# A change to a kernel

A Trainium2 kernel in raw Bass. Each change is traced through the code before it is run; then its result is given, and at the end why.

## The inputs

From the reference program:

~~~python
D_MODEL = 2048
BATCH = 1
SEQ = 256
DEPTH = 1
DEC_BATCH = 8
DEC_SEQ = 16
PAST_LEN = 128
CHUNK = 64
HEAD_DIM = 128
FOX_HEADS = 8
FOX_WIDTH = FOX_HEADS * HEAD_DIM
GDN_HEADS = 8
GDN_DK = 128
GDN_DV = 128
GDN_QK_WIDTH = GDN_HEADS * GDN_DK
GDN_V_WIDTH = GDN_HEADS * GDN_DV
GDN_CONV_CH = 2 * GDN_QK_WIDTH + GDN_V_WIDTH
CONV_W = 4
MIX_WIDTH = FOX_WIDTH + GDN_V_WIDTH
IN_SPLITS = (FOX_WIDTH, FOX_WIDTH, FOX_WIDTH, FOX_HEADS,
             GDN_QK_WIDTH, GDN_QK_WIDTH, GDN_V_WIDTH, GDN_HEADS, GDN_HEADS, GDN_V_WIDTH)
IN_COLS = sum(IN_SPLITS)
QBLK = 128
D_FF = ((8 * D_MODEL + 3 * 256 - 1) // (3 * 256)) * 256
DEEPNORM_ALPHA = (2 * DEPTH) ** 0.25
DEEPNORM_BETA = (8 * DEPTH) ** -0.25
FGATE_BIAS_MEAN = 2.0
DT_MIN = 0.001
DT_MAX = 0.1
LN_EPS = 1e-5
RMS_EPS = 1e-6
L2_EPS = 1e-6
kernel_name = 'hybrid_fox_gdn_streaming_encoder_step'
~~~

The reference program's inputs, by name, type and shape:

~~~text
x_prompt: float32 [1, 256, 2048]
x_sample: float32 [8, 16, 2048]
cache_fox_k: float32 [1, 8, 128, 8, 128]
cache_fox_v: float32 [1, 8, 128, 8, 128]
cache_fox_logf: float32 [1, 8, 128, 8]
state_gdn: float32 [1, 8, 8, 128, 128]
state_gdn_conv: float32 [1, 8, 3, 3072]
ln_in_g: float32 [2048]
ln_in_b: float32 [2048]
w_in: float32 [1, 2048, 7192]
fox_f_bias: float32 [1, 8]
fox_norm_w: float32 [1, 128]
gdn_conv_w: float32 [1, 4, 3072]
gdn_a_log: float32 [1, 8]
gdn_dt_bias: float32 [1, 8]
gdn_norm_w: float32 [1, 128]
w_out: float32 [1, 2048, 2048]
ln_mix_g: float32 [1, 2048]
ln_mix_b: float32 [1, 2048]
ffn_w_gate: float32 [1, 2048, 5632]
ffn_w_up: float32 [1, 2048, 5632]
ffn_w_down: float32 [1, 5632, 2048]
ln_ffn_g: float32 [1, 2048]
ln_ffn_b: float32 [1, 2048]
~~~

## The kernel

This version passes the check below. Parts that the changes do not touch are left out, as marked.

~~~python
from contextlib import ExitStack
import numpy as np
import concourse.bass as bass
from concourse import mybir
F32 = mybir.dt.float32
F32R = mybir.dt.float32r
I32 = mybir.dt.int32
ALU = mybir.AluOpType
ACT = mybir.ActivationFunctionType
AX = mybir.AxisListType.X
P = 128
D = 2048
TT = 3
TOK = TT * P
HEADS = 8
# ... lines 16 to 19 left out
KD = D // P
CW = 512
RAW = 8
RING = 4
A_ACT, A_DVE = 3, 3
LAG = 3
SLOTS = 3
SEG = TOK // NQ
TAP = 4
ALPHA = 2.0 ** 0.25
NEG = -1.0e30
SCALE = HD ** -0.5
FQ, FK, FV, FF = 0, 1024, 2048, 3072
GQ, GA, GZ = 3080, 6152, 6168
NP_IN = KD
G_FOX = 0
G_GDN = G_FOX + HEADS * NP_IN
G_OUT_FOX = G_GDN + HEADS * NP_IN
# ... lines 38 to 43 stand in the diff
NP_DN = (FB[0] * CW // P, FB[1] * CW // P)
G_DN0 = G_UP0 + FB[0] * 2 * NP_IN
G_UP1 = G_DN0 + NCB * NP_DN[0]
G_DN1 = G_UP1 + FB[1] * 2 * NP_IN
G_END = G_DN1 + NCB * NP_DN[1]
C_ID, C_ONE, C_LP, C_LS, C_UP, C_US = (P * n for n in range(6))
C_MP = 6 * P
C_MS = C_MP + 2 * P
C_LV = C_MS + 2 * P
LEVELS = 7
F_OWN = 14
G_OWN = 32
# ... lines 56 to 79 left out
class Course:
    def __init__(self, program):
        self.program, self.at = program, next(program)
    def upto(self, slot):
        while self.at is not None and (slot is None or self.at <= slot):
            self.at = next(self.program, None)
def encoder_layer(nc, x_prompt, x_sample, cache_k, cache_v, cache_logf, state_gdn, state_conv, ln_in_g, ln_in_b,
# ... lines 87 to 91 left out
    top = ExitStack()
    def sem(name):
        if name not in sems:
            sems[name] = top.enter_context(nc.semaphore(name))
        return sems[name]
# ... lines 97 to 102 left out
        return sem(next(name for name, steps in GATE_STEPS.items() if step in steps))
    def gate_count(step):
        return next(steps.index(step) + 1 for steps in GATE_STEPS.values() if step in steps)
    def pool_wait(pool, event, value):
        pool.wait_ge(event, value)
        pool.sem_inc(sem("pool_waited"), 1)
    def sb(ctx, name, shape, dt=F32):
        return ctx.enter_context(nc.sbuf_tensor(name, shape, dt))
    with top:
        cw = sb(top, "cw", [P, TAP * 24])
        x_res = sb(top, "x_res", [P, TT, D])
        aT_hi = sb(top, "aT_hi", [P, KD, TOK], F32R)
        aT_lo = sb(top, "aT_lo", [P, KD, TOK], F32R)
        raw = sb(top, "raw", [P, RAW, CW])
        w_hi = sb(top, "w_hi", [P, RING, CW], F32R)
        w_lo = sb(top, "w_lo", [P, RING, CW], F32R)
        cn = sb(top, "cn", [P, NC])
        bank = [top.enter_context(nc.psum_tensor(f"bank{n}", [P, 512], F32)) for n in range(8)]
        halves = raw[:].rearrange("p a c -> p (a c)")
        gb_last = (halves[:, 0:D], halves[:, D:2 * D])
        ident, ones = cn[:, C_ID:C_ID + P], cn[:, C_ONE:C_ONE + P]
        stats = sb(top, "stats", [P, TT, D // 512, 6])
        moments = sb(top, "moments", [P, TT, 2])
        rstd = sb(top, "rstd", [P, TT])
# ... lines 127 to 132 stand in the diff
            if not first:
                sp.wait_ge(sem("w_split"), g - RAW + 1)
            for dst, src in parts:
                sp.dma_start(dst, src).then_inc(sem(f"w_loaded{slot}"), 16)
        def dmas_of(g):
            return 2 if g < G_OUT_FOX + A_ACT else 1
        def plain_parts(w, row, c0, slot, dmas=1):
            part = CW // dmas
            return [(raw[:, slot, c:c + part], w[bass.ds(row, P), bass.ds(c0 + c, part)]) for c in range(0, CW, part)]
        def head_columns(row, c0, parts, h):
            return w_in[row:row + P, c0:c0 + parts * HEADS * HD].rearrange("p (a h c) -> p a h c", a=parts, c=HD)[:, :, h, :]
        def fox_parts(h, n, slot):
# ... lines 145 to 149 left out
        def landed(g0, n, i, per):
            def total(g):
                return 16 * sum(dmas_of(q) for q in range(g % RAW, g + 1, RAW))
            first = total(g0 + n)
            return first + (total(g0 + n + per) - first) * i if per else first
        def split_act(act, g0, n, i=0, per=0):
            g = g0 + n
            act.wait_ge(sem(f"w_loaded{g % RAW}"), landed(g0, n, i, per))
            if g >= RING:
                act.wait_ge(sem("w_used"), g + per * i - RING + 1)
            nc.scalar.activation(w_hi[:, g % RING], raw[:, g % RAW], ACT.Copy).then_inc(sem("w_high"), 1)
        def split_dve(dve, g0, n, i=0, per=0):
            g = g0 + n
            dve.wait_ge(sem("w_high"), g + per * i + 1)
# ... lines 164 to 173 stand in the diff
                    for j, (l, r) in enumerate(((hi, w_hi), (hi, w_lo), (lo, w_hi))):
                        last = nc.tensor.matmul(acc[t][:, 0:width], l[:, k0 + n, t * P:(t + 1) * P],
                                                r[:, g % RING, 0:width], start=(n == 0 and j == 0),
                                                stop=(n == pieces - 1 and j == 2))
                    if t == TT - 1:
                        last.then_inc(sem("w_used"), 1)
                    elif n == pieces - 1:
                        last.then_inc(sem(name + "_done"), 1)
                    if between is not None:
# ... lines 183 to 188 stand in the diff
            else:
                eng.wait_ge(sem("w_used"), g_end)
        def rsqrt(y, x, tmp, after):
            after(nc.vector.tensor_scalar(y.bitcast(I32), x.bitcast(I32), -0.5, float(0x5F3759DF), ALU.mult, ALU.add))
            for _ in range(3):
                after(nc.vector.tensor_tensor(tmp, y, y, ALU.mult))
                after(nc.vector.scalar_tensor_tensor(out=tmp, in0=tmp, scalar=-0.5, in1=x, op0=ALU.mult,
                                                     op1=ALU.mult))
                after(nc.vector.scalar_tensor_tensor(out=y, in0=tmp, scalar=1.5, in1=y, op0=ALU.add, op1=ALU.mult))
        chain = [0]
        def link(dve, ins):
            chain[0] += 1
            ins.then_inc(sem("dve_chain"), 1)
            dve.wait_ge(sem("dve_chain"), chain[0])
        QUARTERS = D // CW
        ROUNDS = TT * QUARTERS
        def row_stats(t, q):
            return nc.vector.bn_stats(stats[:, t, bass.ds(q, 1), :].rearrange("p a b -> p (a b)"),
                                      x_res[:, t, bass.ds(q * CW, CW)])
        def moments_dve(dve, ts, after_stats=None):
            for t in ts:
                last = nc.vector.bn_aggr(moments[:, t, :], stats[:, t].rearrange("p a b -> p (a b)"))
            link(dve, last)
            s = slice(ts[0], ts[-1] + 1)
            link(dve, nc.vector.tensor_scalar(var[:, s], moments[:, s, 1], 1e-5, None, ALU.add))
            rsqrt(rstd[:, s], var[:, s], pol[:, s], lambda ins: link(dve, ins))
            nc.vector.scalar_tensor_tensor(out=shift[:, s], in0=moments[:, s, 0], scalar=-1.0, in1=rstd[:, s],
                                           op0=ALU.mult, op1=ALU.mult).then_inc(sem("ln_moments"), 1)
        def quarter(r):
            t, q = divmod(r, QUARTERS)
            return t, x_res[:, t, q * CW:(q + 1) * CW], slice(q * CW, (q + 1) * CW)
        def normalise_act(act, r, norm, moments_count):
            if moments_count is not None:
                act.wait_ge(sem("ln_moments"), moments_count)
            t, x, _ = quarter(r)
            nc.scalar.activation(x, x, ACT.Identity, scale=rstd[:, t:t + 1], bias=shift[:, t:t + 1])\
                .then_inc(sem("ln_unit"), 1)
        def scale_dve(dve, r, gb, norm):
            if r == 0:
                dve.wait_ge(sem("gb_in"), 32 * (norm + 1))
            dve.wait_ge(sem("ln_unit"), ROUNDS * norm + r + 1)
            _, x, c = quarter(r)
            nc.vector.tensor_tensor(x, x, gb[0][:, c], ALU.mult).then_inc(sem("ln_scaled"), 1)
        def shift_pool(pool, r, gb, norm):
            if r == 0:
                pool_wait(pool, sem("gb_in"), 32 * (norm + 1))
            pool_wait(pool, sem("ln_scaled"), ROUNDS * norm + r + 1)
            _, x, c = quarter(r)
            nc.gpsimd.tensor_tensor(x, x, gb[1][:, c], ALU.add).then_inc(sem("ln_done"), 1)
        def load_gb(eng, gb, g, b):
            eng.dma_start(gb[0], g.partition_broadcast(P)).then_inc(sem("gb_in"), 16)
            eng.dma_start(gb[1], b.partition_broadcast(P)).then_inc(sem("gb_in"), 16)
        def x_transpose_pe(pe, r, norm):
            t, k4 = divmod(r, KD // 4)
            pe.wait_ge(sem("ln_done"), ROUNDS * norm + r + 1)
            if r >= 2:
                pe.wait_ge(sem("x_low"), ROUNDS * norm + r - 1)
            for k in range(4):
                c = (k4 * 4 + k) * P
                last = nc.tensor.transpose(bank[6 + r % 2][:, k * P:(k + 1) * P], x_res[:, t, c:c + P], ident)
            last.then_inc(sem("x_ps"), 1)
# ... lines 250 to 253 left out
        def x_evac_act(act, r, norm):
            act.wait_ge(sem("x_ps"), ROUNDS * norm + r + 1)
            dst, src = x_evac(r, aT_hi)
            nc.scalar.activation(dst, src, ACT.Copy).then_inc(sem("x_high"), 1)
        def x_evac_dve(dve, r, norm):
            dve.wait_ge(sem("x_high"), ROUNDS * norm + r + 1)
            lo, src = x_evac(r, aT_lo)
            nc.vector.tensor_tensor(lo, src, x_evac(r, aT_hi)[0], ALU.subtract).then_inc(sem("x_low"), 1)
# ... lines 262 to 279 left out
        with mid:
            mixT_hi = sb(mid, "mixT_hi", [P, 2 * HEADS, TOK], F32R)
            mixT_lo = sb(mid, "mixT_lo", [P, 2 * HEADS, TOK], F32R)
            work_a = sb(mid, "work_a", [P, 3 * TOK + 3 * TT * HD])
            work_b = sb(mid, "work_b", [P, 2 * NB * HD])
            gb = (work_a[:, 0:D], work_b[:, 0:D])
# ... lines 286 to 300 left out
            with ExitStack() as ctx:
# ... lines 302 to 320 left out
                def gates_pe(pe):
                    yield 0
                    pe.wait_ge(sem("x_low"), ROUNDS)
# ... lines 324 to 367 left out
                def gates_act(act):
# ... lines 369 to 374 left out
                    nc.scalar.activation(gT[:], bank[3][0:24, 0:TOK], ACT.Copy).then_inc(gate_event("gT"), 1)
                    yield 20
                    act.wait_ge(gate_event("mag"), gate_count("mag"))
                    nc.scalar.activation(mag[:], mag[:], ACT.Exp, scale=-1.0).then_inc(gate_event("emag"), 1)
                    act.wait_ge(gate_event("emag"), gate_count("emag"))
                    nc.scalar.activation(mag[:], mag[:], ACT.Ln, bias=1.0).then_inc(gate_event("lnmag"), 1)
                    nc.scalar.activation(beta[:], gate[:, :, 16:24], ACT.Tanh, scale=0.5).then_inc(gate_event("tanhb"), 1)
# ... lines 382 to 387 left out
                def gates_dve(dve):
                    yield 0
                    dve.wait_ge(gate_event("wg_high"), gate_count("wg_high"))
                    nc.vector.tensor_tensor(wg_lo[:], wg[:], wg_hi[:], ALU.subtract).then_inc(gate_event("wg_low"), 1)
# ... lines 392 to 398 left out
                    bias = gbias[:].unsqueeze(1).broadcast_to([P, TT, 24])
# ... lines 400 to 439 left out
                def start_sp(sp):
                    sp.dma_start(x_res[:, 0, :], x_prompt[0, 0:P, :]).then_inc(sem("x_in0"), 16)
                    load_gb(sp, gb, ln_in_g, ln_in_b)
                    sp.dma_start(x_res[:, 1, :], x_prompt[0, P:2 * P, :]).then_inc(sem("x_in1"), 16)
                    sp.dma_start(x_res[:, 2, :], x_sample.rearrange("b s d -> (b s) d")).then_inc(sem("x_in2"), 16)
# ... lines 445 to 450 left out
                def start_pool(pool):
# ... lines 452 to 457 left out
                    pool_wait(pool, sem("bias_zero"), 1)
                    pool.dma_start(gbias[:, 0:8], fox_f_bias[0].partition_broadcast(P)).then_inc(sem("small"), 16)
                    pool.dma_start(gbias[:, 8:16], gdn_dt_bias[0].partition_broadcast(P)).then_inc(sem("small"), 16)
                    pool.dma_start(alog[:], gdn_a_log[0].partition_broadcast(P)).then_inc(sem("small"), 16)
# ... lines 462 to 472 left out
                    pool_wait(pool, gate_event("lf_ready"), gate_count("lf_ready"))
# ... lines 474 to 477 left out
                    pool_wait(pool, sem("lf_stored"), 32)
# ... lines 479 to 506 left out
                def start_pe(pe):
# ... lines 508 to 510 left out
                    gemm(pe, G_FOX, NP_IN, aT_hi, aT_lo, 0, 3 * HD, ACC, "acc", 0, first=True,
                         between=Course(gates_pe(pe)))
# ... lines 513 to 517 left out
            with ExitStack() as ctx:
# ... lines 519 to 543 left out
                def fox_pe(pe, h):
# ... lines 545 to 588 left out
                    nc.tensor.transpose(b7[:, 0:P], sc[:, 2, 0:P], ident).then_inc(sem("f_pT_ps1"), 1)
# ... lines 590 to 637 left out
                def fox_dve(dve, h):
# ... lines 639 to 652 left out
                    nc.vector.tensor_copy(kT, b4[:, 0:TOK]).then_inc(sem("f_kT"), 1)
                    W("f_row_ps")
                    nc.vector.tensor_tensor(fb[:, 0, :], b7[:, 0:P], cn[:, C_MP + P:C_MP + 2 * P], ALU.add)
                    nc.vector.tensor_tensor(fb[:, 1:5, :], tiles(b7[:, :], 4), tiles(cn[:, C_MP:C_MP + 4 * P], 4),
                                            ALU.add).then_inc(sem("f_fb"), 1)
# ... lines 658 to 697 left out
                    nc.vector.scalar_tensor_tensor(
                        out=mixT_lo[:, bass.ds(h, 1), :], in0=b3[:, 0:TOK].unsqueeze(1), scalar=nwf[:],
                        in1=mixT_hi[:, bass.ds(h, 1), :], op0=ALU.mult, op1=ALU.subtract).then_inc(sem("f_mix"), 1)
                    assert own[0] == F_OWN
                def fox_evac(act, h, t):
                    wait_acc(act, "acc", h, t, G_FOX + NP_IN * (h + 1))
# ... lines 704 to 706 left out
                    act.sem_inc(sem("acc_free"), 1)
                def gdn_evac(act, h, t):
                    wait_acc(act, "acc", HEADS + h, t, G_GDN + NP_IN * (h + 1))
                    nc.scalar.activation(gbuf[:, t, :], bank[t][:, :], ACT.Copy).then_inc(sem("g_buf"), 1)
                    act.wait_ge(sem("g_buf"), TT * h + t + 1)
                    act.sem_inc(sem("acc_free"), 1)
# ... lines 713 to 722 left out
                def fox_pool(pool):
# ... lines 724 to 726 left out
                    def store(h, last):
                        pool_wait(pool, sem("f_buf"), TT * (h + 1))
# ... lines 729 to 734 left out
                        if not last:
                            pool_wait(pool, sem("f_kcT_ps1"), h + 1)
                            load_cache(kc, cache_k, h + 1, "kc_in")
                            pool_wait(pool, sem("f_o_ps"), h + 1)
                            load_cache(vc, cache_v, h + 1, "vc_in")
                    pool_wait(pool, sem("ln_done"), ROUNDS)
# ... lines 741 to 745 left out
                    pool_wait(pool, sem("f_stored"), 64 * HEADS)
# ... lines 747 to 765 left out
            with ExitStack() as ctx:
# ... lines 767 to 779 left out
                qkdT = sb(ctx, "qkdT", [P, TT, P])
# ... lines 781 to 910 left out
                def gdn_act(act, h):
# ... lines 912 to 916 left out
                    for a in range(3):
# ... lines 918 to 921 left out
                        nc.scalar.activation(cv[:, a, :], cvb[a][:, 0:TOK], ACT.Copy,
                                             scale=cw[:, bass.ds((TAP - 1) * 24 + a * 8 + h, 1)])\
# ... lines 924 to 941 left out
                    nc.scalar.activation(qTn, b4[:, 0:TOK], ACT.Copy).then_inc(sem("g_qT"), 1)
# ... lines 943 to 951 left out
                    nc.scalar.activation(U[:], tiles(b5[:, 0:TOK]), ACT.Copy).then_inc(sem("g_U"), 1)
                    W("g_qkdT_ps")
                    nc.scalar.activation(qkdT[:], tiles(b3[:, 0:TOK]), ACT.Copy).then_inc(sem("g_qkdT"), 1)
# ... lines 955 to 961 left out
                    nc.scalar.activation(zg, gbuf[:, :, 3 * HD:], ACT.Tanh, scale=0.5).then_inc(sem("g_thz"), 1)
# ... lines 963 to 967 left out
                    nc.scalar.activation(mixT_hi[:, bass.ds(h + HEADS, 1), :], b6[:, 0:TOK].unsqueeze(1), ACT.Copy,
                                         scale=nwg2[:]).then_inc(sem("g_mix_hi"), 1)
                def gdn_dve(dve, h):
# ... lines 971 to 985 left out
                    for a in range(3):
# ... lines 987 to 989 left out
                        for r in range(TAP - 1):
                            w = cw[:, bass.ds(r * 24 + a * 8 + h, 1)]
                            ins = V.scalar_tensor_tensor(out=out, in0=ext[:, a, :, r:r + NQ], scalar=w, in1=out,
# ... lines 993 to 1018 left out
                    V.tensor_copy(kTn, b5[:, 0:TOK]).then_inc(sem("g_kT"), 1)
                    yield 21
                    W("g_dec_ps")
                    for t in range(TT):
                        m = C_MP if t < 2 else C_MS
                        ins = V.scalar_tensor_tensor(out=dec[:, t, :], in0=tl(b3, t), scalar=col(Gc, t),
# ... lines 1025 to 1027 left out
                    for t in range(TT):
                        ins = V.scalar_tensor_tensor(out=A[:, t, :], in0=tl(b6, t), scalar=col(beta, t),
# ... lines 1030 to 1035 left out
                    V.tensor_tensor(qkd[:], tiles(b7[:, 0:TOK]), dec[:], ALU.mult).then_inc(sem("g_qkd"), 1)
# ... lines 1037 to 1041 left out
                    V.scalar_tensor_tensor(out=R[:, 2, :], in0=b7[:, 0:P], scalar=col(nbe, 2), in1=nq[:, 2, 2, :],
                                           op0=ALU.mult, op1=ALU.add).then_inc(sem("g_R2"), 1)
# ... lines 1044 to 1072 left out
                    for t in range(TT):
                        ins = V.scalar_tensor_tensor(out=R[:, t, :], in0=go[:, t, :], scalar=1.0, in1=go[:, t, :],
# ... lines 1075 to 1079 left out
                    for t in range(TT):
                        ins = V.scalar_tensor_tensor(out=go[:, t, :], in0=go[:, t, :], scalar=grs[:, t:t + 1],
# ... lines 1082 to 1092 left out
                    V.scalar_tensor_tensor(out=mixT_lo[:, bass.ds(h + HEADS, 1), :], in0=b6[:, 0:TOK].unsqueeze(1),
                                           scalar=nwg2[:], in1=mixT_hi[:, bass.ds(h + HEADS, 1), :], op0=ALU.mult,
                                           op1=ALU.subtract).then_inc(sem("g_mix"), 1)
# ... lines 1096 to 1101 left out
                def gdn_pool(pool, h):
                    G = nc.gpsimd
                    def W(name):
                        pool_wait(pool, sem(name), h + 1)
                    for a in range(3):
                        pool_wait(pool, sem("g_ext"), 3 * h + a + 1)
# ... lines 1108 to 1113 left out
                    pool_wait(pool, sem("g_buf"), TT * (h + 1))
# ... lines 1115 to 1129 left out
                    G.tensor_scalar(zg, zg, 1.0, None, ALU.add).then_inc(sem("g_zg1"), 1)
# ... lines 1131 to 1151 left out
                def gdn_sp(sp):
                    sp.wait_ge(sem("f_kcT_ps1"), HEADS)
                    load_state(sp, 0)
                    for n in range(RAW + A_DVE, NP_IN):
                        loads(sp, G_GDN + NP_IN + n, n % RAW, gdn_parts(1, n, n % RAW))
                    with sp.Fori(0, HEADS - 2) as i:
                        for n in range(NP_IN):
                            next_state(sp, n, i)
                            loads(sp, G_GDN + 2 * NP_IN + n + NP_IN * i, n % RAW, gdn_parts(i + 2, n, n % RAW))
                    for n in range(NCB * NP_HALF):
                        c, m = divmod(n, NP_HALF)
                        next_state(sp, n, HEADS - 2)
                        loads(sp, G_OUT_FOX + n, n % RAW, plain_parts(w_out, m * P, c * CW, n % RAW,
                                                                      dmas_of(G_OUT_FOX + n)))
                    with sp.Fori(0, NCB) as c:
                        for n in range(NP_HALF):
                            loads(sp, G_OUT_GDN + n + NP_HALF * c, n % RAW,
# ... lines 1169 to 1180 stand in the diff
                    act.wait_ge(sem("f_stored"), 64 * HEADS)
                    with act.Fori(0, HEADS - 1) as i:
                        act_block(act, G_GDN + NP_IN, i, NP_IN, Course(gdn_act(act, i)), lambda t: (
                            act.wait_ge(sem("g_o"), i + 1), gdn_evac(act, i + 1, t)))
                    mixer = Course(gdn_act(act, HEADS - 1))
# ... lines 1186 to 1194 stand in the diff
                        last = row_stats(t, c)
                    return last
                def out_evac(dve, blk, c, t, scale):
                    wait_acc(dve, "acc", blk, t, G_OUT_FOX + NP_HALF * (blk - 2 * HEADS + 1))
                    xs = x_res[:, t, bass.ds(c * CW, CW)]
                    nc.vector.scalar_tensor_tensor(out=xs, in0=xs, scalar=scale, in1=bank[t][:, :], op0=ALU.mult,
                                                   op1=ALU.add).then_inc(sem("acc_free"), 1)
                def gdn_stage_dve(dve):
                    dve.sem_inc(sem("g_state"), 1)
                    dve.sem_inc(sem("g_mix"), 1)
                    with dve.Fori(0, HEADS - 1) as i:
                        dve_block(dve, G_GDN + NP_IN, i, NP_IN, Course(gdn_dve(dve, i)))
                    mixer = Course(gdn_dve(dve, HEADS - 1))
                    for n in range(NCB * NP_HALF):
                        c, m = divmod(n, NP_HALF)
                        mixer.upto(SLOTS * n + SLOTS - 1)
                        split_dve(dve, G_OUT_FOX + A_DVE, n)
# ... lines 1212 to 1224 stand in the diff
                             Course(gdn_pe(pe, i)))
                    mixer = Course(gdn_pe(pe, HEADS - 1))
                    for c in range(NCB):
# ... lines 1228 to 1262 stand in the diff
                return BLK_MIX + j0 + (NCB if j0 else 0)
            def four(b):
                return b[:, :].rearrange("p (k c) -> p k c", k=4)
            def gate_pe(pe, g0, j0, i, between=None, ahead=0):
                g, ii, per = stream(g0, i)
                blk = gate_block(j0) + ahead + (i if per == 0 else 0)
                gemm(pe, g + 2 * NP_IN * ahead, NP_IN, aT_hi, aT_lo, 0, CW, ACC, "acc", blk, ii, per, 1, between)
            def up_pe(pe, g0, j0, i):
                g, ii, per = stream(g0, i)
                gemm(pe, g + NP_IN, NP_IN, aT_hi, aT_lo, 0, CW, ACC2, "acc2", j0 + 1 + (i if per == 0 else 0), ii,
                     per, 1)
            def hidden_pe(pe, j, last=False):
                for t in range(TT):
# ... lines 1276 to 1278 left out
                    for k in range(4):
                        ins = nc.tensor.transpose(bank[6 + t % 2][:, k * P:(k + 1) * P],
                                                  hb[:, t, k * P:(k + 1) * P], ident)
# ... lines 1282 to 1285 left out
            def hidden_act(act, i, j):
                for t in range(TT):
                    yield HIDDEN_AT[t]
                    act.wait_ge(sem("h_ps"), TT * j + t + 1)
                    nc.scalar.activation(hT_hi[:, bass.ds(4 * i, 4), t * P:(t + 1) * P], four(bank[6 + t % 2]),
                                         ACT.Copy).then_inc(sem("h_hi"), 1)
            def hidden_dve(dve, i, j):
                for t in range(TT):
# ... lines 1294 to 1296 left out
                    nc.vector.tensor_tensor(hT_lo[:, ks, cs], four(bank[6 + t % 2]), hT_hi[:, ks, cs],
                                            ALU.subtract).then_inc(sem("h_bank"), 1)
            def up_act(act, g0, j0, i):
                for t in range(TT):
                    wait_acc(act, "acc", gate_block(j0) + i, t, g0 + NP_IN + 2 * NP_IN * i)
# ... lines 1302 to 1306 left out
            def up_dve(dve, g0, j0, i):
                j = j0 + i
                for t in range(TT):
                    dve.wait_ge(sem("sg_tanh"), TT * j + t + 1)
                    nc.vector.scalar_tensor_tensor(out=sg[:, t, :], in0=sg[:, t, :], scalar=1.0,
                                                   in1=bank[t][:, :], op0=ALU.add, op1=ALU.mult)\
                        .then_inc(sem("acc_free"), 1)
# ... lines 1314 to 1316 left out
                dve.wait_ge(sem("acc_free"), TT * (gate_block(j0) + i) + TT)
# ... lines 1318 to 1324 left out
            def splits_beside(split, eng, ahead, g, pieces, i=0, per=0, course=None, end=None):
                for n in range(pieces):
                    if course is not None:
                        course.upto(SLOTS * n + SLOTS - 1)
                    if end is None or g + ahead + n < end:
                        split(eng, g + ahead, n, i, per)
                if course is not None:
                    course.upto(None)
            def down_evac(dve, half, c, t, blk):
                wait_acc(dve, "acc", blk, t, (G_DN0, G_DN1)[half] + NP_DN[half] * (c + 1))
                xs = x_res[:, t, bass.ds(c * CW, CW)]
                nc.vector.scalar_tensor_tensor(out=xs, in0=xs, scalar=(ALPHA if half == 0 else 1.0),
                                               in1=bank[t][:, :], op0=ALU.mult, op1=ALU.add)\
                    .then_inc(sem("acc_free"), 1)
            BLK_DN = (BLK_MIX + FB[0], BLK_MIX + FB[0] + NCB + FB[1])
            def ffn_sp(sp):
                def up_loads(g0, j0, i, skip):
                    for n in range(skip, 2 * NP_IN):
                        w, m = (w_gate, n) if n < NP_IN else (w_up, n - NP_IN)
                        per = 0 if isinstance(i, int) else 2 * NP_IN
                        loads(sp, g0 + n + per * (i if per else 0), n % RAW,
                              plain_parts(w, m * P, (j0 + i) * CW, n % RAW))
                def down_loads(g0, half, c, per):
                    for n in range(NP_DN[half]):
                        slot = (g0 + n) % RAW
                        loads(sp, g0 + n + per * (c if per else 0), slot,
                              plain_parts(w_down, (half * NP_DN[0] + n) * P, c * CW, slot))
                up_loads(G_UP0, 0, 0, RAW + A_DVE)
                with sp.Fori(0, FB[0] - 1) as i:
                    up_loads(G_UP0 + 2 * NP_IN, 1, i, 0)
                with sp.Fori(0, NCB) as c:
                    down_loads(G_DN0, 0, c, NP_DN[0])
                with sp.Fori(0, FB[1]) as i:
                    up_loads(G_UP1, FB[0], i, 0)
                for c in range(NCB):
                    down_loads(G_DN1 + NP_DN[1] * c, 1, c, 0)
                sp.wait_ge(sem("w_split"), G_END)
# ... lines 1362 to 1368 stand in the diff
                                      Course(hidden_act(act, i, j0 + i)))
                    up_act(act, g0, j0, FB[n] - 1)
                half(0, G_UP0, 0)
                splits_beside(split_act, act, A_ACT, G_DN0, NP_DN[0], course=Course(hidden_act(act, FB[0] - 1, FB[0] - 1)))
                with act.Fori(1, NCB) as c:
                    splits_beside(split_act, act, A_ACT, G_DN0, NP_DN[0], c, NP_DN[0])
                half(1, G_UP1, FB[0])
                splits_beside(split_act, act, A_ACT, G_DN1, NP_DN[1] * NCB,
                              course=Course(hidden_act(act, FB[1] - 1, FB[0] + FB[1] - 1)), end=G_END)
            def ffn_dve(dve):
# ... lines 1379 to 1385 stand in the diff
                                      Course(hidden_dve(dve, i, j0 + i)))
                    up_dve(dve, g0, j0, FB[n] - 1)
                def down_block(n, g, c, i=0, per=0, course=None, end=None):
                    splits_beside(split_dve, dve, A_DVE, g, NP_DN[n], i, per, course, end)
# ... lines 1390 to 1395 stand in the diff
                half(1, G_UP1, FB[0])
                for c in range(NCB):
                    down_block(1, G_DN1 + c * NP_DN[1], c, end=G_END, course=(
                        Course(hidden_dve(dve, FB[1] - 1, FB[0] + FB[1] - 1)) if c == 0 else None))
                    dve.wait_ge(sem("acc_free"), TT * (BLK_DN[1] + c + 1))
                    for t in range(TT):
                        last = row_stats(t, c)
# ... lines 1403 to 1409 stand in the diff
                    up_pe(pe, g0, j0, FB[n] - 1)
                half(0, G_UP0, 0)
                gemm(pe, G_DN0, NP_DN[0], hT_hi, hT_lo, 0, CW, ACC, "acc", BLK_DN[0],
                     between=Course(hidden_pe(pe, FB[0] - 1, True)))
                with pe.Fori(1, NCB) as c:
                    gemm(pe, G_DN0, NP_DN[0], hT_hi, hT_lo, 0, CW, ACC, "acc", BLK_DN[0], c, NP_DN[0], 1)
                half(1, G_UP1, FB[0])
                for c in range(NCB):
                    gemm(pe, G_DN1 + NP_DN[1] * c, NP_DN[1], hT_hi, hT_lo, 0, CW, ACC, "acc", BLK_DN[1] + c,
                         between=Course(hidden_pe(pe, FB[0] + FB[1] - 1, True)) if c == 0 else None)
# ... lines 1420 to 1440 stand in the diff
            def _(sp):
                start_sp(sp)
                fox_sp(sp)
                gdn_sp(sp)
                ffn_sp(sp)
                end_sp(sp)
            @block.gpsimd
            def _(pool):
                start_pool(pool)
                fox_pool(pool)
                gdn_stage_pool(pool)
                ln1_pool(pool)
                end_pool(pool)
            @block.scalar
            def _(act):
# ... lines 1456 to 1458 left out
                ln1_act(act)
                ffn_act(act)
                end_act(act)
            @block.vector
            def _(dve):
# ... lines 1464 to 1466 left out
                ln1_dve(dve)
                ffn_dve(dve)
                end_dve(dve)
            @block.tensor
# ... lines 1471 to 1498 left out
~~~

## The check

Each version is built for the chip and then run in the instruction-level simulator with its race detector on. The run must end, and the outputs must be finite and agree with the reference within bounds. A version can fail by a data race, a semaphore race, a deadlock, NaN or inf, wrong values, a read of memory that it has not written, or a refusal by the build. The simulator fills memory that was never written with NaN and refuses most reads of bytes that still belong to an earlier tile.

## Change 1, to the kernel above

~~~diff
--- before.py
+++ after.py
@@ -38,6 +38,7 @@
 NCB = D // CW
 NP_HALF = NP_IN // 2
 G_OUT_GDN = G_OUT_FOX + NCB * NP_HALF
+G_OUT_LAST = G_OUT_GDN + (NCB - 1) * NP_HALF
 G_UP0 = G_OUT_GDN + NCB * NP_HALF
 FB = (6, 5)
 KH = FB[0] * CW // P
@@ -127,6 +128,7 @@
         var = sb(top, "var", [P, TT])
         pol = sb(top, "pol", [P, TT])
         shift = sb(top, "shift", [P, TT])
+        gb1 = sb(top, "gb1", [P, 2, KD])
         nwf = sb(top, "nwf", [P, 1])
         ACC, ACC2 = bank[0:3], bank[3:6]
         def loads(sp, g, slot, parts, first=False):
@@ -164,10 +166,12 @@
             nc.vector.tensor_tensor(w_lo[:, g % RING], raw[:, g % RAW], w_hi[:, g % RING],
                                     ALU.subtract).then_inc(sem("w_split"), 1)
         def gemm(pe, g0, pieces, hi, lo, k0, width, acc, name, block, i=0, per=0, blocks_per=0, between=None,
-                 first=False, ends=True, slot0=0):
+                 first=False, ends=True, slot0=0, ready=None):
             for n in range(pieces):
                 g = g0 + n
                 pe.wait_ge(sem("w_split"), g + per * i + 1)
+                if ready is not None:
+                    ready(n)
                 for t in range(TT):
                     if n == 0 and not first:
                         pe.wait_ge(sem(name + "_free"), TT * (block - 1 + blocks_per * i) + t + 1)
@@ -183,6 +187,25 @@
                         between.upto(slot0 + SLOTS * n + t)
             if between is not None and ends:
                 between.upto(None)
+        def gemm_tiles_last(pe, g0, pieces, hi, lo, k0, acc, name, block):
+            def product(n, t):
+                g = g0 + n
+                pe.wait_ge(sem("w_split"), g + 1)
+                if n == 0:
+                    pe.wait_ge(sem(name + "_free"), TT * (block - 1) + t + 1)
+                for j, (l, r) in enumerate(((hi, w_hi), (hi, w_lo), (lo, w_hi))):
+                    last = nc.tensor.matmul(acc[t][:, :], l[:, k0 + n, t * P:(t + 1) * P], r[:, g % RING, :],
+                                            start=(n == 0 and j == 0), stop=(n == pieces - 1 and j == 2))
+                if t == TT - 1:
+                    last.then_inc(sem("w_used"), 1)
+                elif n == pieces - 1:
+                    last.then_inc(sem(name + "_done"), 1)
+            for n in range(pieces - RING):
+                for t in range(TT):
+                    product(n, t)
+            for t in range(TT):
+                for n in range(pieces - RING, pieces):
+                    product(n, t)
         def wait_acc(eng, name, block, t, g_end):
             if t < TT - 1:
                 eng.wait_ge(sem(name + "_done"), (TT - 1) * block + t + 1)
@@ -1169,12 +1192,13 @@
                                   plain_parts(w_out, (NP_HALF + n) * P, c * CW, n % RAW))
                     store_state(sp, HEADS - 1)
                     sp.wait_ge(sem("g_S_out"), 32 * HEADS)
-                    sp.wait_ge(sem("g_mix"), HEADS + 1)
-                    load_gb(sp, gb, ln_mix_g[0], ln_mix_b[0])
                     sp.wait_ge(sem("g_rows_out"), 16 * (NB + 1) * HEADS)
                     for n in range(RAW + A_DVE):
                         loads(sp, G_UP0 + n, n % RAW, plain_parts(w_gate, n * P, 0, n % RAW))
                 def gdn_stage_pool(pool):
+                    for n, v in enumerate((ln_mix_g, ln_mix_b)):
+                        pool.dma_start(gb1[:, n, :], v[0].rearrange("(k p) -> p k", p=P),
+                                       allow_slow_non_contiguous=True).then_inc(sem("gb1_in"), 16)
                     with pool.Fori(0, HEADS) as i:
                         gdn_pool(pool, i)
                 def gdn_stage_act(act):
@@ -1186,9 +1210,11 @@
                     for n in range(NCB * NP_HALF):
                         mixer.upto(SLOTS * n + SLOTS - 1)
                         split_act(act, G_OUT_FOX + A_ACT, n)
-                    with act.Fori(0, NCB) as c:
+                    with act.Fori(0, NCB - 1) as c:
                         for n in range(NP_HALF):
                             split_act(act, G_OUT_GDN + A_ACT, n, c, NP_HALF)
+                    for n in range(NP_HALF - A_ACT):
+                        split_act(act, G_OUT_LAST + A_ACT, n)
                 def stats_of_block(dve, c, acc_free):
                     dve.wait_ge(sem("acc_free"), acc_free)
                     for t in range(TT):
@@ -1212,13 +1238,22 @@
                         if m == NP_HALF - 1:
                             for t in range(TT):
                                 out_evac(dve, 2 * HEADS + c, c, t, ALPHA)
-                    with dve.Fori(0, NCB) as c:
+                    with dve.Fori(0, NCB - 1) as c:
                         for n in range(NP_HALF):
                             split_dve(dve, G_OUT_GDN + A_DVE, n, c, NP_HALF)
                         for t in range(TT):
                             out_evac(dve, 2 * HEADS + NCB + c, c, t, 1.0)
-                        stats_of_block(dve, c, TT * (2 * HEADS + NCB + 1 + c)).then_inc(sem("x_stats"), 1)
-                    dve.wait_ge(sem("x_stats"), NCB)
+                        stats_of_block(dve, c, TT * (2 * HEADS + NCB + 1 + c))
+                    for n in range(NP_HALF - A_DVE):
+                        split_dve(dve, G_OUT_LAST + A_DVE, n)
+                    blk = 2 * HEADS + 2 * NCB - 1
+                    for t in range(TT):
+                        if t == TT - 1:
+                            split_dve(dve, G_UP0, 0)
+                        out_evac(dve, blk, NCB - 1, t, 1.0)
+                        dve.wait_ge(sem("acc_free"), TT * blk + t + 1)
+                        last = row_stats(t, NCB - 1)
+                    link(dve, last)
                 def gdn_stage_pe(pe):
                     with pe.Fori(0, HEADS - 1) as i:
                         gemm(pe, G_GDN + NP_IN, NP_IN, aT_hi, aT_lo, 0, CW, ACC, "acc", HEADS + 1, i, NP_IN, 1,
@@ -1228,35 +1263,94 @@
                         gemm(pe, G_OUT_FOX + NP_HALF * c, NP_HALF, mixT_hi, mixT_lo, 0, CW, ACC, "acc",
                              2 * HEADS + c, between=mixer, ends=c == NCB - 1, slot0=SLOTS * NP_HALF * c)
                     pe.wait_ge(sem("g_mix"), HEADS + 1)
-                    with pe.Fori(0, NCB) as c:
+                    with pe.Fori(0, NCB - 1) as c:
                         gemm(pe, G_OUT_GDN, NP_HALF, mixT_hi, mixT_lo, HEADS, CW, ACC, "acc", 2 * HEADS + NCB, c,
                              NP_HALF, 1)
-            with ExitStack() as ctx:
-                def ln1_pool(pool):
-                    for r in range(ROUNDS):
-                        shift_pool(pool, r, gb, 1)
-                def ln1_act(act):
-                    for r in range(ROUNDS + LAG):
-                        if r < ROUNDS:
-                            normalise_act(act, r, 1, TT + 1 if r == 0 else None)
-                        if r >= LAG:
-                            x_evac_act(act, r - LAG, 1)
-                def ln1_dve(dve):
-                    moments_dve(dve, range(TT))
-                    for r in range(ROUNDS + LAG):
-                        if r < ROUNDS:
-                            scale_dve(dve, r, gb, 1)
-                        if r >= LAG:
-                            x_evac_dve(dve, r - LAG, 1)
-                def ln1_pe(pe):
-                    for r in range(ROUNDS):
-                        x_transpose_pe(pe, r, 1)
+                    gemm_tiles_last(pe, G_OUT_LAST, NP_HALF, mixT_hi, mixT_lo, HEADS, ACC, "acc", 2 * HEADS + 2 * NCB - 1)
         BLK_MIX = 2 * HEADS + 2 * NCB
         with ExitStack() as ctx:
             hT_hi = sb(ctx, "hT_hi", [P, KH, TOK], F32R)
             hT_lo = sb(ctx, "hT_lo", [P, KH, TOK], F32R)
             sg = sb(ctx, "sg", [P, TT, CW])
             hb = sb(ctx, "hb", [P, TT, CW])
+            xt = sb(ctx, "xt", [P, 2, TOK])
+            gbq = sb(ctx, "gbq", [P, 2, CW])
+            def ln1_quarter(q, t):
+                return x_res[:, t, q * CW:(q + 1) * CW]
+            def ln1_pool(pool):
+                for q in range(QUARTERS):
+                    if q > 0:
+                        pool_wait(pool, sem("x_whole"), TT * q)
+                    else:
+                        pool_wait(pool, sem("n1_ps"), 1)
+                    for n, v in enumerate((ln_mix_g, ln_mix_b)):
+                        pool.dma_start(gbq[:, n, :], v[0, q * CW:(q + 1) * CW].partition_broadcast(P))\
+                            .then_inc(sem("gbq_in"), 16)
+                    pool_wait(pool, sem("gbq_in"), 32 * (q + 1))
+                    pool_wait(pool, sem("n1_ps"), 4 * (q + 1))
+                    for t in range(TT):
+                        x = ln1_quarter(q, t)
+                        nc.gpsimd.tensor_tensor(x, x, gbq[:, 0, :], ALU.mult).then_inc(sem("x_times"), 1)
+                    for t in range(TT):
+                        x = ln1_quarter(q, t)
+                        pool_wait(pool, sem("x_times"), TT * q + t + 1)
+                        nc.gpsimd.tensor_tensor(x, x, gbq[:, 1, :], ALU.add).then_inc(sem("x_whole"), 1)
+            def ln1_unit_act(act, q):
+                x = ln1_quarter(q, 0)
+                nc.scalar.activation(x, x, ACT.Identity, scale=rstd[:, 0:1], bias=shift[:, 0:1])\
+                    .then_inc(sem("n1_unit_act"), 1)
+            def ln1_unit_dve(q):
+                for t in (1, 2):
+                    x = ln1_quarter(q, t)
+                    nc.vector.tensor_scalar(x, x, rstd[:, t:t + 1], shift[:, t:t + 1], ALU.mult, ALU.add)\
+                        .then_inc(sem("n1_unit_dve"), 1)
+            def ln1_act(act):
+                for n in range(A_ACT):
+                    split_act(act, G_UP0, n)
+                act.wait_ge(sem("gb1_in"), 32)
+                act.wait_ge(sem("ln_moments"), TT + 1)
+                ln1_unit_act(act, 0)
+                for k in range(KD):
+                    act.wait_ge(sem("n1_ps"), k + 1)
+                    if k >= 2:
+                        act.wait_ge(sem("n1_low"), k - 1)
+                    nc.scalar.activation(xt[:, k % 2, :], bank[6 + k % 2][:, 0:TOK], ACT.Identity,
+                                         scale=gb1[:, 0, k:k + 1], bias=gb1[:, 1, k:k + 1]).then_inc(sem("n1_val"), 1)
+                    if k % 4 == 1 and k // 4 + 1 < QUARTERS:
+                        ln1_unit_act(act, k // 4 + 1)
+                    split_act(act, G_UP0 + A_ACT, k)
+            def ln1_dve(dve):
+                moments_dve(dve, range(TT))
+                dve.wait_ge(sem("ln_moments"), TT + 1)
+                ln1_unit_dve(0)
+                for k in range(KD):
+                    dve.wait_ge(sem("n1_val"), k + 1)
+                    nc.vector.tensor_copy(aT_hi[:, k, :], xt[:, k % 2, :]).then_inc(sem("n1_high"), 1)
+                    dve.wait_ge(sem("n1_high"), k + 1)
+                    nc.vector.tensor_tensor(aT_lo[:, k, :], xt[:, k % 2, :], aT_hi[:, k, :], ALU.subtract)\
+                        .then_inc(sem("n1_low"), 1)
+                    split_dve(dve, G_UP0 + 1, k)
+                    if k % 4 == 1 and k // 4 + 1 < QUARTERS:
+                        ln1_unit_dve(k // 4 + 1)
+                for n in range(1, A_DVE):
+                    split_dve(dve, G_UP0 + NP_IN, n)
+            def ln1_pe(pe):
+                def turn(k):
+                    pe.wait_ge(sem("n1_unit_act"), k // 4 + 1)
+                    pe.wait_ge(sem("n1_unit_dve"), 2 * (k // 4 + 1))
+                    if k >= 2:
+                        pe.wait_ge(sem("n1_val"), k - 1)
+                    for t in range(TT):
+                        last = nc.tensor.transpose(bank[6 + k % 2][:, t * P:(t + 1) * P],
+                                                   x_res[:, t, k * P:(k + 1) * P], ident)
+                    last.then_inc(sem("n1_ps"), 1)
+                def turns():
+                    for k in range(2, KD):
+                        yield SLOTS * (k - 2) + 1
+                        turn(k)
+                turn(0), turn(1)
+                gemm(pe, G_UP0, NP_IN, aT_hi, aT_lo, 0, CW, ACC, "acc", BLK_MIX, between=Course(turns()),
+                     ready=lambda n: pe.wait_ge(sem("n1_low"), n + 1))
             def stream(g0, i):
                 return (g0 + 2 * NP_IN * i, 0, 0) if isinstance(i, int) else (g0, i, 2 * NP_IN)
             def gate_block(j0):
@@ -1362,7 +1456,8 @@
                 load_gb(sp, gb_last, ln_ffn_g[0], ln_ffn_b[0])
             def ffn_act(act):
                 def half(n, g0, j0):
-                    splits_beside(split_act, act, A_ACT, g0, NP_IN)
+                    if n > 0:
+                        splits_beside(split_act, act, A_ACT, g0, NP_IN)
                     with act.Fori(0, FB[n] - 1) as i:
                         up_act(act, g0, j0, i)
                         splits_beside(split_act, act, A_ACT, g0 + 2 * NP_IN, NP_IN, i, 2 * NP_IN,
@@ -1379,7 +1474,8 @@
                 dve.sem_inc(sem("h_bank"), 2)
                 dve.sem_inc(sem("acc2_free"), TT)
                 def half(n, g0, j0):
-                    splits_beside(split_dve, dve, A_DVE, g0, NP_IN)
+                    if n > 0:
+                        splits_beside(split_dve, dve, A_DVE, g0, NP_IN)
                     with dve.Fori(0, FB[n] - 1) as i:
                         up_dve(dve, g0, j0, i)
                         splits_beside(split_dve, dve, A_DVE, g0 + 2 * NP_IN, NP_IN, i, 2 * NP_IN,
@@ -1390,6 +1486,7 @@
                     for t in range(TT):
                         down_evac(dve, n, c, t, BLK_DN[n] + c)
                 half(0, G_UP0, 0)
+                dve.wait_ge(sem("x_whole"), ROUNDS)
                 down_block(0, G_DN0, 0, course=Course(hidden_dve(dve, FB[0] - 1, FB[0] - 1)))
                 with dve.Fori(1, NCB) as c:
                     down_block(0, G_DN0, c, c, NP_DN[0])
@@ -1403,7 +1500,8 @@
                 link(dve, last)
             def ffn_pe(pe):
                 def half(n, g0, j0):
-                    gate_pe(pe, g0, j0, 0)
+                    if n > 0:
+                        gate_pe(pe, g0, j0, 0)
                     with pe.Fori(0, FB[n] - 1) as i:
                         up_pe(pe, g0, j0, i)
                         gate_pe(pe, g0, j0, i, Course(hidden_pe(pe, j0 + i)), ahead=1)
@@ -1420,21 +1518,21 @@
         with ExitStack() as ctx:
             def end_sp(sp):
                 for r in range(ROUNDS):
-                    sp.wait_ge(sem("ln_done"), ROUNDS * 2 + r + 1)
+                    sp.wait_ge(sem("ln_done"), ROUNDS + r + 1)
                     t, x, c = quarter(r)
                     dst = y_prompt[0, t * P:(t + 1) * P, :] if t < 2 else y_sample.rearrange("b s d -> (b s) d")
                     sp.dma_start(dst[:, c], x).then_inc(sem("y_stored"), 16)
                 sp.wait_ge(sem("y_stored"), 16 * ROUNDS)
             def end_act(act):
                 for r in range(ROUNDS):
-                    normalise_act(act, r, 2, TT + 2 if r == 0 else None)
+                    normalise_act(act, r, 1, TT + 2 if r == 0 else None)
             def end_dve(dve):
                 moments_dve(dve, range(TT))
                 for r in range(ROUNDS):
-                    scale_dve(dve, r, gb_last, 2)
+                    scale_dve(dve, r, gb_last, 1)
             def end_pool(pool):
                 for r in range(ROUNDS):
-                    shift_pool(pool, r, gb_last, 2)
+                    shift_pool(pool, r, gb_last, 1)
         with ExitStack() as ctx:
             block = ctx.enter_context(nc.Block())
             @block.sync
~~~

### Trace

1. Hunks.
   - Constants: `G_OUT_LAST` = `G_OUT_GDN` + 3·8.
   - Top: `gb1` [P,2,16], 128 B.
   - `gemm` gains `ready`. `gemm_tiles_last` is new (banks 0-2, `w_used`, `acc_done`).
   - SP: the `g_mix` wait and the mix `load_gb` go.
   - Pool: two `gb1` DMAs on `gb1_in`.
   - ACT and DVE: the out-projection loop runs 3 trips plus a static tail. `x_stats` goes, and DVE splits `G_UP0` before the last evacuation.
   - PE: 3 trips, then the new gemm.
   - LN1: moves into the FFN scope with `xt`, `gbq`, banks 6/7 and the `n1_*`, `x_times`, `x_whole`, `gbq_in` semaphores.
   - FFN: the first gate work of `half` is skipped when n is 0, and DVE waits on `x_whole`.
   - End: norm index 2 becomes 1.

2. Split coverage. The ACT loop of 3 trips from `G_OUT_GDN + 3` ends at `G_OUT_LAST + 2`. `range(NP_HALF - A_ACT)` gives 5 splits, local pieces 3..7, ending at `G_UP0 - 1`. DVE does the same 5. ACT then splits `G_UP0` 0,1,2 and 3+k for k = 0..15, so up to 18. DVE splits 0, then 1..16, then 17 and 18. The removed `splits_beside` calls covered 3..18 after a loop that reached 2, so each piece is split exactly once.

3. `gemm_tiles_last`. Pieces 0..3 run over three tiles, then t=0 takes pieces 4..7, t=1 likewise, then t=2. Can piece 7 be split while pieces 4..6 are unused? It needs `w_used` for piece 3, which was given in the first phase. `w_used` for pieces 4..7 comes only at t=2, after the tile 0 and 1 matmuls of those pieces. The Trainium skill page on TensorE says MATMULs complete in program order, so no ring slot is overwritten early. The ring of four holds exactly those pieces.

4. Counts for that block, blk = 23. PE waits `acc_free` 66+t+1, and block 22 brings it to 69. `acc_done` gets two increments, and DVE waits 47 and 48. For t=2 it waits `w_used` at `G_OUT_FOX + 8·8 = G_UP0`, reached by piece 7 at t=2. DVE then waits `acc_free` 69+t+1 after its own increment, before `row_stats`. These agree.

5. `split_dve(dve, G_UP0, 0)` before the t=2 evacuation: could this close a cycle? It needs ACT's split of `G_UP0`, which needs `w_used` at least `G_UP0 - 3`, given by piece 4 at t=2. What PE needs from DVE for that, w_split up to `G_UP0` among it, was done earlier. The load needs `w_split` at least `G_UP0 - 7` and the SP output waits, none of which follow this DVE instruction in the printed code. No cycle.

6. Stats. The loop's bn_stats carry no increment now. `link(dve, last)` waits for the last one, and VectorE is a strict FIFO, so the earlier ones precede it. Its wait stands before `bn_aggr`. `moments_dve` links its own chain and raises `ln_moments` to TT+1, the value ACT and DVE both wait for.

7. LN1 start. ACT does `ln1_unit_act(0)` and DVE tiles 1 and 2. PE `turn(0)` waits 1 and 2 on these. ACT k=0 reads bank 6, writes `xt[0]`, raises `n1_val` to 1 and splits piece 3 (needs `w_used` `G_UP0`). k=1 reads bank 7, does unit 1 and splits piece 4, which needs gate piece 0 used. PE piece 0 needs `n1_low` 1, and after t=1 it runs `turn(2)`, which needs `n1_val` 1. Both are available without ACT k=1's split.

8. Middle trip. ACT's split at k needs piece k-1 used. That piece holds `turn(k+1)`, needing `n1_val` k (from ACT k-1), and needs `n1_low` k (from DVE k-1). DVE k-1 splits piece k, needing ACT's split at k-3. For k=3, piece 2 holds `turn(4)`, needing unit_act 2 and unit_dve 4; both units follow trip k=1. For k=15, piece 14 has no turn, since turn 15 lies in piece 13. Each dependency points to an earlier trip, so no deadlock.

9. Reuse of `xt` and banks. ACT at k≥2 waits `n1_low` k-1, meaning both DVE reads of `xt[k%2]` from k-2 have ended (`n1_high` is waited between them). PE at turn k waits `n1_val` k-1, ACT's read of that bank; ACT is its only reader. `hidden_pe` on banks 6/7 is a possible successor. Its credit, `dve.sem_inc(sem("h_bank"), 2)`, follows DVE's wait for `n1_val` 16. The `h_bank` wait itself is left out.

10. The move from the `mid` scope. `xt` and `gbq` can lie on old mixer buffers. Could an output DMA still be reading them? ACT's first `split_act(act, G_UP0, 0)` waits for a load that SP issues after `g_S_out` and `g_rows_out`. `xt` is written after that, and `gbq` after `n1_ps` 1, which follows unit_act. The lost SP `g_mix` wait is covered for these writes by PE's `pe.wait_ge(sem("g_mix"), HEADS + 1)`, and `gb` is no longer loaded into `work_a`/`work_b`.

11. Pool. Quarter q waits `n1_ps` 4(q+1), so PE has read it and both units are complete. Each add waits its `x_times`. The next `gbq` load waits `x_whole` 3q, so both old rows have been read. `gbq_in` 32(q+1) is a full count with no later DMA in flight. Twelve `x_whole` increments meet ROUNDS = 12 before DVE's first `down_evac`. ACT and DVE units of quarter q+1 touch other columns.

12. Parameters. `gb1[p,k] = v[128k+p]`, matching a transposed block k. ACT waits `gb1_in` 32, both DMAs in full. Four-byte runs are slow but well under ring scale: 2048 elements per DMA. Whether that DMA keyword is already used stands in unseen lines.

13. Operands. ACT writes `xt` from fp32 PSUM with [P,1] scale and bias. DVE's pointer scalars are both fp32. The Pool ops touch only SBUF. `aT_hi` was last read by the GDN gemms, before the mix blocks. `ready` holds gate piece n until both aT halves of k=n exist, and the later up gemm follows all 16.

14. End counts. `gb_in` gets 32 from LN-in and 32 from `gb_last`, waited at 64. `ln_unit`, `ln_scaled` and `ln_done` continue from 12. `ln_moments` TT+2 is right.

15. Space. The FFN scope is 2·36864 + 2·6144 + 3072 + 4096 = 93184 B. The printed top, without `cn`, is about 107372 B. `NC` is left out, so the total cannot be formed; under about 208 KiB it leaves about 12 KB for `cn`, whose printed part ends at column 1280 before the level masks. That stays an unclosed risk, as does the semaphore total (ten names added).

16. Weighing: no fault follows from the printed lines. The riskiest new access is ACT's and Pool's write into the reused scope (`xt`, `gbq`), closed by the `w_loaded` wait in `split_act(act, G_UP0, n)` behind SP's output waits. The forecast is a pass, with a space refusal as the main remaining doubt.

Verdict before the run: it passes the check (chance of passing: 82 in 100).

### Result

The version passed the check.

## Why change 1 passed

A near version failed with a data race:

~~~text
RaceCondition: Single-core race (core 0)
WRITE(gbq) without proper synchronization with prior op READ(qkdT) which is PE instruction #3767, but this WRITE is only synchronized with PE instructions through #3762. The current op is SDMA packets on SWDGE queue 0 (qPoolDynamic) engines 0,1,2,3,4,5,6,7,8,9,10,11,12,13,14,15 (#137 on engine 0).
Prior Instruction I-8064 :  PE Matmult out=[dt.float32@bank7_set:[[512, 128], [1, 128]]] in=[dt.float32@work_a_set+384:[[2304, 128], [1, 128]], dt.float32@qkdT_set:[[384, 128], [1, 128]]] start_tensor_calc=True stop_tensor_calc=True tile_size=(128, 128) tile_position=(0, 0) 
[cut]
~~~

From that version to this one:

~~~diff
--- before.py
+++ after.py
@@ -1282,4 +1282,6 @@
                     if q > 0:
                         pool_wait(pool, sem("x_whole"), TT * q)
+                    else:
+                        pool_wait(pool, sem("n1_ps"), 1)
                     for n, v in enumerate((ln_mix_g, ln_mix_b)):
                         pool.dma_start(gbq[:, n, :], v[0, q * CW:(q + 1) * CW].partition_broadcast(P))\
~~~

The place most likely to break was the first `gbq` load. `gbq` belongs to the FFN scope and takes bytes that the closed mixer scope had given to `qkdT`. Pool reaches `ln1_pool` as soon as its own mixer work ends, while PE may still have later reads of the mixer buffers outstanding.

The near version had no wait at q = 0. Its message names exactly this: the write of `gbq` by SWDGE queue 0 against PE instruction #3767, a matmul that reads `qkdT` into bank 7. The write was ordered only after PE instructions through #3762. Later quarters already waited for `x_whole`.

The line that keeps this version right is `pool_wait(pool, sem("n1_ps"), 1)`. The increment sits on the last transpose of `turn(0)`, which PE issues after all mixer matmuls and the whole out-projection. The Trainium skill's PSUM and TensorE pages state that MATMULs complete in program order and that an increment on the engine instruction marks completion, so #3767 has ended when the count arrives. `turn(0)` also waits for `n1_unit_act` 1 and `n1_unit_dve` 2, which places the load behind earlier ACT and DVE work as well.

The deciding rule, that a write needs a wait covering the prior readers of its bytes on other engines, comes from the message. The near version's behaviour on a chip was not run.

The trace in hindsight. The forecast was right. Step 10 decided it, naming "`gbq` after `n1_ps` 1", but it asked only whether an output DMA was still reading and never named PE's reads of `qkdT`.

Step 16 is false for `gbq`: "closed by the `w_loaded` wait in `split_act(act, G_UP0, n)`". That wait is ACT's and stood in the near version too, where it did not hold back Pool's load; the hazard shown is a PE read, and Pool's own wait for `n1_ps` 1 on the transpose closes it.

The other numbers recount correctly: 93184, 107372, block 23, and ten semaphore names. The pass settles the doubts on space, the semaphore total and the DMA keyword in steps 12 and 15. Step 9's `h_bank` wait and step 15's `NC` rested on left-out lines.

To carry over. When a new buffer reuses the bytes of a closed scope, list the old readers and writers on every engine and find, for its first write, the waits that show the last of them complete. A loop whose wait applies only from the second trip leaves the first write open unless another wait covers the earlier users of its bytes.
